# A change to a kernel

A Trainium2 kernel in raw Bass. Each change is traced through the code before it is run; then its result is given, and at the end why.

## The inputs

From the reference program:

~~~python
D_MODEL = 1024
BATCH = 1
SEQ = 1024
DEPTH = 1
CHUNK = 64
N_Q_HEADS = 8
N_KV_HEADS = 2
GQA_GROUP = N_Q_HEADS // N_KV_HEADS
HEAD_DIM = 64
ATT_WIDTH = N_Q_HEADS * HEAD_DIM
ATT_KV_WIDTH = N_KV_HEADS * HEAD_DIM
WINDOW = 128
BAND_CHUNKS = WINDOW // CHUNK
ROPE_THETA = 10000.0
DN_HEADS = 4
DN_HEAD_DIM = 128
DN_WIDTH = DN_HEADS * DN_HEAD_DIM
DN_QKV = 3 * DN_WIDTH
CONV_K = 4
D_FF = 4 * D_MODEL
N_BRANCHES = 2
IN_SPLITS = (ATT_WIDTH, ATT_KV_WIDTH, ATT_KV_WIDTH, DN_QKV, DN_HEADS, DN_HEADS, DN_WIDTH, N_BRANCHES * D_MODEL)
IN_COLS = int(sum(IN_SPLITS))
SPLIT_POINTS = tuple(int(v) for v in np.cumsum(IN_SPLITS)[:-1])
DEEPNORM_ALPHA = (2 * DEPTH) ** 0.25
DEEPNORM_BETA = (8 * DEPTH) ** -0.25
LN_EPS = 1e-5
RMS_EPS = 1e-6
kernel_name = "hybrid_swa_sink_gated_deltanet_deepnorm"
_drawn_inputs = setup_inputs
def setup_inputs(seed: int = 0) -> dict:
    key = jax.random.key(seed)
    ks = jax.random.split(key, 16)
    L = DEPTH
    nrm = jax.random.normal
    x = nrm(ks[0], (BATCH, SEQ, D_MODEL), jnp.float32)
    w_in = nrm(ks[1], (L, D_MODEL, IN_COLS), jnp.float32) * D_MODEL ** -0.5
    attn_sink = nrm(ks[2], (L, N_Q_HEADS), jnp.float32) * 0.5
    conv_w = nrm(ks[3], (L, CONV_K, DN_QKV), jnp.float32) * CONV_K ** -0.5
    a_log = jnp.log(jax.random.uniform(ks[4], (L, DN_HEADS), jnp.float32, minval=1.0, maxval=16.0))
    dt = jnp.exp(jax.random.uniform(ks[5], (L, DN_HEADS), jnp.float32, minval=math.log(1e-3), maxval=math.log(1e-1)))
    dt_bias = dt + jnp.log(-jnp.expm1(-dt))
    dn_norm_w = 1.0 + 0.1 * nrm(ks[6], (L, DN_HEAD_DIM), jnp.float32)
    w_branch_attn = nrm(ks[7], (L, ATT_WIDTH, D_MODEL), jnp.float32) * ATT_WIDTH ** -0.5
    w_branch_dn = nrm(ks[8], (L, DN_WIDTH, D_MODEL), jnp.float32) * DN_WIDTH ** -0.5
    w_out = nrm(ks[9], (L, D_MODEL, D_MODEL), jnp.float32) * (D_MODEL ** -0.5) * DEEPNORM_BETA
    ln1_g = 1.0 + 0.1 * nrm(ks[10], (L, D_MODEL), jnp.float32)
    ln1_b = 0.02 * nrm(ks[11], (L, D_MODEL), jnp.float32)
    w_up = nrm(ks[12], (L, D_MODEL, D_FF), jnp.float32) * D_MODEL ** -0.5
    w_down = nrm(ks[13], (L, D_FF, D_MODEL), jnp.float32) * (D_FF ** -0.5) * DEEPNORM_BETA
    ln2_g = 1.0 + 0.1 * nrm(ks[14], (L, D_MODEL), jnp.float32)
    ln2_b = 0.02 * nrm(ks[15], (L, D_MODEL), jnp.float32)
    return {'x': x, 'w_in': w_in, 'attn_sink': attn_sink, 'conv_w': conv_w, 'a_log': a_log, 'dt_bias': dt_bias, 'dn_norm_w': dn_norm_w, 'w_branch_attn': w_branch_attn, 'w_branch_dn': w_branch_dn, 'w_out': w_out, 'ln1_g': ln1_g, 'ln1_b': ln1_b, 'w_up': w_up, 'w_down': w_down, 'ln2_g': ln2_g, 'ln2_b': ln2_b}
def setup_inputs(seed=0):
    import zlib
    import numpy as np
    out = dict(_drawn_inputs(seed))
    spreads = {}
    factors = {'attn_sink': 8.0, 'a_log': 3.564, 'dn_norm_w': 3.307, 'ln1_b': 2.714, 'ln2_b': 2.878}
    for name, (base, spread) in spreads.items():
        noise = np.random.default_rng([zlib.crc32(name.encode()), seed]).standard_normal(out[name].shape)
        drawn = base * np.exp(spread * noise) if base else spread * noise
        out[name] = __import__('jax').numpy.asarray(drawn.astype(out[name].dtype))
    for name, factor in factors.items():
        out[name] = (out[name] * factor).astype(out[name].dtype)
    return out
~~~

## The kernel

This version passes the check below. Parts that the changes do not touch are left out, as marked.

~~~python
from contextlib import ExitStack
import numpy as np
import concourse.bass as bass
from concourse import mybir
F32 = mybir.dt.float32
F32R = mybir.dt.float32r
I32 = mybir.dt.int32
ALU = mybir.AluOpType
ACT = mybir.ActivationFunctionType
AX = mybir.AxisListType.X
P = 128
D = 1024
S = 1024
KT = D // P
NT = S // P
HALF = S // 2
CH = 64
HD = 64
NH = 4
FF = 4 * D
N_DN, N_DZ, N_Q, N_K, N_GATE = 12, 4, 4, 1, 16
B_Q = N_DN
B_K = B_Q + N_Q
B_DZ = B_K + N_K
B_GATE = B_DZ + N_DZ
N_PARK = B_GATE + N_GATE
B_BR = N_PARK
B_OUT = B_BR + KT
B_FFN = B_OUT + KT
NG = FF // (4 * P)
N_BLOCKS = B_FFN + 8 * NG
PAD = CH
AVW = P + 2 * NH
ALPHA = 2.0 ** 0.25
LN_EPS, RMS_EPS = 1e-5, 1e-6
QSCALE = float(P) ** -0.5
SSCALE = float(HD) ** -0.5
BIG = 1e30
MAGIC = float(0x5F3759DF)
G_RAW, G_CUM, G_BETA, G_NBEG, G_EG, G_EGL, G_SDE, G_SDO, G_MASK = 0, 4, 8, 12, 16, 20, 24, 28, 32
NV = 36
C_ID, C_UB, C_MU, C_ML, C_LV, C_ONE = 0, 1, 2, 3, 4, 10
NC = 11
KB = 1024
SLOT_KB = [160, 168, 64, 72, 184, 176, 80, 88]
RING2_KB = [176, 184]
def constants():
# ... lines 48 to 68 left out
def hybrid_block(nc, A, out):
    with ExitStack() as ctx:
        base = 16512
        def at(name, kb, shape, dt=F32, extra=0):
            return nc.alloc_sbuf_tensor_at(name, shape, dt, offset=base + kb * KB + extra)
        def sem(name):
            return ctx.enter_context(nc.semaphore(name))
        park = nc.dram_tensor("park", [N_PARK, P, PAD + S], F32, kind="Internal").ap()
        vpark = nc.dram_tensor("vpark", [PAD + S, P], F32, kind="Internal").ap()
        xh = at("xh", 0, [P, KT, S], F32R)
# ... lines 79 to 141 left out
        acc = at("acc", 0, [P, NT, 2, D])
        hff = at("hff", 0, [P, NT, 2, 2, HALF], F32R)
        x1 = at("x1", 96, [P, NT, 2, KT, P], F32R)
        lngb = at("lngb", 152, [P, 2, D])
        xres = [at(f"xres{t}", 96 + 8 * t, [P, D])[:, :] for t in range(NT - 1)] + [at("xres7", 200, [P, D], extra=512)[:, :]]
        ln2gb = at("ln2gb", 96, [P, 2, D])
        fin = [at(f"fin{i}", 104, [P, D], extra=4096 * i) for i in range(NT)]
        ring2h = [at(f"ring2h{s}", RING2_KB[s], [P, KT, P], F32R) for s in range(2)]
        ring2l = [at(f"ring2l{s}", RING2_KB[s] + 4, [P, KT, P], F32R) for s in range(2)]
        slh = [at(f"slh{s}", SLOT_KB[s], [P, KT, P], F32R) for s in range(8)]
        sll = [at(f"sll{s}", SLOT_KB[s] + 4, [P, KT, P], F32R) for s in range(8)]
        raw = [at(f"raw{s}", 192 + 4 * s, [P, KT * P]) for s in range(2)]
        cst = at("cst", 200, [P, NC, P])
        G = at("G", 200, [P, NT, NV], extra=5632)
# ... lines 156 to 180 left out
        bst = at("bst", 200, [P, NT, 2, 6], extra=4608)
        bmv = at("bmv", 200, [P, NT, 2], extra=4992)
        lva, lrs, lnt, nmr = [at(name, 200, [P, NT], extra=5056 + 32 * i) for i, name in enumerate(("lva", "lrs", "lnt", "nmr"))]
        relu = [at(f"relu{i}", 200, [P, HALF], extra=512 + 2048 * i) for i in range(2)]
        ps = [ctx.enter_context(nc.psum_tensor(f"ps{i}", [P, 512], F32)) for i in range(8)]
# ... lines 186 to 193 left out
        w_raw_in = [sem(f"w_raw_in{i}") for i in range(2)]
        w_hi = sem("w_hi")
        w_ready = sem("w_ready")
        uni_mm = sem("uni_mm")
        uni_out = sem("uni_out")
        x_in = [sem(f"x_in{i}") for i in range(NT)]
# ... lines 200 to 287 left out
        out_used = sem("out_used")
        oz_mm = sem("oz_mm")
        z_ok = sem("z_ok")
        xr_in = [sem(f"xr_in{i}") for i in range(8)]
        gb_in = sem("gb_in")
        zz_ok = sem("zz_ok")
        x1_ok = sem("x1_ok")
        x1t_mm = sem("x1t_mm")
        x1h_ok = sem("x1h_ok")
        x1l_ok = sem("x1l_ok")
        up_mm = sem("up_mm")
        rl_ok = sem("rl_ok")
        hf_ok = sem("hf_ok")
        hh_ok = sem("hh_ok")
        hl_ok = sem("hl_ok")
        dn_mm = sem("dn_mm")
        acc_ok = sem("acc_ok")
        fin_pool = sem("fin_pool")
        fin_dve = sem("fin_dve")
        fin_g = sem("fin_g")
        st_ok = sem("st_ok")
        nrm_ok = sem("nrm_ok")
        g_ok = sem("g_ok")
        w_hi_act = sem("w_hi_act")
        gb2_in = sem("gb2_in")
        res_out = sem("res_out")
# ... lines 314 to 317 left out
        def _(sp):
# ... lines 319 to 412 left out
            for t in range(NT):
# ... lines 414 to 416 left out
                sp.dma_start(xres[t], A["x"][t * P:(t + 1) * P, :]).then_inc(xr_in[t], 16)
            load_w(B_FFN, B_FFN % 2)
            load_w(B_FFN + 1, (B_FFN + 1) % 2)
            for n in range(B_FFN + 2, B_FFN + 8):
                load_w(n, n % 2)
            with sp.Fori(1, NG) as g:
                for j in range(8):
                    load_w(8 * g + (B_FFN + j), (B_FFN + j) % 2)
            sp.wait_ge(up_mm, 8 * NG - 4)
            sp.dma_start(ln2gb[:, :, :], A["ln2"]).then_inc(gb2_in, 16)
            def store(t):
                sp.dma_start(out[t * P:(t + 1) * P, :], fin[t][:, :]).then_inc(res_out, 16)
            for t in range(6):
                if t < 4:
                    sp.wait_ge(fin_pool, t + 1)
                else:
                    sp.wait_ge(fin_dve, t - 3)
                store(t)
            t = NT - 1
            for n in range(2):
                sp.wait_ge(fin_dve, n + 3)
                sp.dma_start(out[t * P:(t + 1) * P, n * 512:(n + 1) * 512], fin[t][:, n * 512:(n + 1) * 512]).then_inc(res_out, 16)
            sp.wait_ge(fin_pool, 5)
            store(6)
# ... lines 441 to 447 left out
        def _(pool):
            def split(m, rawslot, hi, lo, n=None):
# ... lines 450 to 455 left out
                pool.tensor_tensor(lo[:, :, :], src, hi[:, :, :].bitcast(F32), ALU.subtract).then_inc(w_ready, 1)
            def split_lo(rawslot, hi, lo, u):
                src = raw[rawslot][:, :].rearrange("p (k c) -> p k c", k=KT)
                pool.wait_ge(w_hi_act, u + 1)
                pool.tensor_tensor(lo[:, :, :], src, hi[:, :, :].bitcast(F32), ALU.subtract).then_inc(w_ready, 1)
# ... lines 461 to 519 left out
            for j in range(8):
                split_lo((B_FFN + j) % 2, slh[j], sll[j], j)
            with pool.Fori(1, NG) as g:
                for j in range(4):
                    pool.wait_ge(up_mm, 8 * g + (j - 3))
                    split(4 * g + (B_FFN + j) // 2, (B_FFN + j) % 2, slh[j], sll[j], 4 * g + (B_FFN - 4 + j))
                for j in range(4, 8):
                    split_lo((B_FFN + j) % 2, slh[j], sll[j], 4 * g + j)
            pool.wait_ge(gb2_in, 16)
            for i, t in enumerate((0, 1, 2, 3, 6)):
                pool.wait_ge(nrm_ok, t + NT + 1)
                pool.tensor_tensor(fin[t][:, :], fin[t][:, :], ln2gb[:, 0, :], ALU.mult).then_inc(fin_g, 1)
                pool.wait_ge(fin_g, i + 1)
                pool.tensor_tensor(fin[t][:, :], fin[t][:, :], ln2gb[:, 1, :], ALU.add).then_inc(fin_pool, 1)
        @block.scalar
        def _(act):
# ... lines 536 to 728 left out
            def norm(t, dst, base):
                act.wait_ge(st_ok, base + t + 1)
                act.activation(dst, acc[:, t, 0, :], ACT.Identity, bias=nmr[:, t:t + 1], scale=lrs[:, t:t + 1]).then_inc(nrm_ok, 1)
            def x1_hi(t):
                for n in range(2):
                    act.wait_ge(x1t_mm, 2 * t + n + 1)
                    cp(x1[:, t, 0, 4 * n:4 * n + 4, :], hv(ps[4 + 2 * (t % 2) + n])).then_inc(x1h_ok, 1)
            def acc_start(t):
                act.wait_ge(x1_ok, t + 1)
                act.activation(acc[:, t, 0, :], acc[:, t, 1, :], ACT.Copy, scale=ALPHA).then_inc(zz_ok, 1)
            def w_hi_part(g, j):
                if isinstance(g, int) and g == 0:
                    if j < 7:
                        act.wait_ge(out_used, j + 1)
                    else:
                        act.wait_ge(oz_mm, 2 * NT)
                elif j == 4:
                    act.wait_ge(dn_mm, 16 * g)
                n = B_FFN + j
                act.wait_ge(w_raw_in[n % 2], 64 * g + 16 * (n // 2) + 16)
                cp(slh[j][:, :, :], raw[n % 2][:, :].rearrange("p (k c) -> p k c", k=KT)).then_inc(w_hi_act, 1)
            for t in range(4):
                norm(t, acc[:, t, 1, :], 0)
            norm(4, acc[:, 4, 1, :], 0)
            norm(5, acc[:, 5, 1, :], 0)
            x1_hi(0)
            acc_start(0)
            x1_hi(1)
            x1_hi(2)
            w_hi_part(0, 0)
            w_hi_part(0, 1)
            x1_hi(3)
            norm(6, acc[:, 6, 1, :], 0)
            w_hi_part(0, 2)
            w_hi_part(0, 3)
            x1_hi(4)
            norm(7, acc[:, 7, 1, :], 0)
            acc_start(1)
            acc_start(2)
            acc_start(3)
            def ffn_up(g, h, after=None):
                blocks = h == (0 if isinstance(g, int) else 1)
                if blocks:
                    w_hi_part(g, 4)
                    w_hi_part(g, 5)
                for f in range(4):
                    u = 8 * g + (4 * h + f)
                    act.wait_ge(up_mm, u + 1)
                    if not (isinstance(u, int) and u < 2):
                        act.wait_ge(hl_ok, u - 1)
                    act.activation(relu[f % 2][:, :], ps[f][:, :], ACT.Relu).then_inc(rl_ok, 1)
                    act.wait_ge(hf_ok, u + 1)
                    cp(hff[:, 4 * h + f, 1, 0, :], relu[f % 2][:, :]).then_inc(hh_ok, 1)
                    if after:
                        after(f)
                    if blocks and f in (1, 2):
                        w_hi_part(g, 5 + f)
            def rest_hi(f):
                for t in {1: (5, 6), 2: (7,)}.get(f, ()):
                    x1_hi(t)
            act.wait_ge(z_ok, 2 * NT)
            ffn_up(0, 0, rest_hi)
            for t in range(4, NT):
                acc_start(t)
            ffn_up(0, 1)
            with act.Fori(1, NG) as g:
                ffn_up(g, 0)
                ffn_up(g, 1)
            for t in range(NT):
                norm(t, fin[t][:, :], NT)
        @block.vector
        def _(dve):
# ... lines 801 to 1004 left out
            PER = 34
# ... lines 1006 to 1039 left out
            def combine(t):
                dve.wait_ge(xr_in[t], 16)
# ... lines 1042 to 1080 left out
            def ffn_up(g, h, after=None):
                for f in range(4):
                    u = 8 * g + (4 * h + f)
                    dve.wait_ge(rl_ok, u + 1)
                    r = relu[f % 2][:, :]
                    tt(r, r, r, ALU.mult).then_inc(hf_ok, 1)
                    dve.wait_ge(hh_ok, u + 1)
                    tt(hff[:, 4 * h + f, 1, 1, :], r, hff[:, 4 * h + f, 1, 0, :].bitcast(F32), ALU.subtract).then_inc(hl_ok, 1)
                    if after:
                        after(f)
            def add_down(g, h, i):
                t, n = 4 * h + i // 2, i % 2
                if isinstance(g, int) and g == 0 and n == 0:
                    dve.wait_ge(zz_ok, t + 1)
                dve.wait_ge(dn_mm, 16 * g + (8 * h + i + 1))
                a = acc[:, t, 0, n * 512:(n + 1) * 512]
                tt(a, a, ps[4 + i % 4][:, :], ALU.add).then_inc(acc_ok, 1)
            def ffn_down(g, h):
                for i in range(8):
                    add_down(g, h, i)
            def rest_lo(f):
                for t in {1: (5, 6), 2: (7,)}.get(f, ()):
                    x1_lo(t)
            ffn_up(0, 0, rest_lo)
            ffn_up(0, 1)
            ffn_down(0, 0)
            with dve.Fori(1, NG - 1) as g:
                ffn_up(g, 0)
                ffn_down(g - 1, 1)
                ffn_up(g, 1)
                ffn_down(g, 0)
            def stats2(t):
                dve.wait_ge(acc_ok, 16 * (NG - 1) + 2 * t + 2)
                stats(t)
            def scale2(t, cols):
                r = fin[t][:, cols]
                dve.wait_ge(nrm_ok, NT + t + 1)
                if t == 4:
                    dve.wait_ge(gb2_in, 16)
                chain(tt(r, r, ln2gb[:, 0, cols], ALU.mult))
                tt(r, r, ln2gb[:, 1, cols], ALU.add).then_inc(fin_dve, 1)
            ffn_up(NG - 1, 0)
            ffn_down(NG - 2, 1)
            ffn_up(NG - 1, 1)
            for t in range(4):
                add_down(NG - 1, 0, 2 * t)
                add_down(NG - 1, 0, 2 * t + 1)
                stats2(t)
            deviation(0, 4)
            for t in range(4, NT):
                add_down(NG - 1, 1, 2 * t - 8)
                if t == 6:
                    scale2(4, slice(0, D))
                add_down(NG - 1, 1, 2 * t - 7)
                stats2(t)
                if t < 6:
                    deviation(t, t + 1)
            deviation(6, 8)
            scale2(5, slice(0, D))
            scale2(7, slice(0, 512))
            scale2(7, slice(512, D))
        @block.tensor
        def _(pe):
# ... lines 1144 to 1460 left out
            def ffn_up(g, h, after=None):
                for f in range(4):
                    u = 8 * g + (4 * h + f)
                    if h == 0:
                        pe.wait_ge(w_ready, 8 * g + (B_FFN + f + 1))
                    if isinstance(g, int) and g == 0 and h == 0:
                        pe.wait_ge(z_ok, 14 if f < 2 else 16)
                        pe.wait_ge(x1l_ok, 8)
                    else:
                        pe.wait_ge(rl_ok, u - 3)
                    if h == 1 and isinstance(g, int) and g == 0:
                        pe.wait_ge(x1l_ok, 16)
                    for k in range(KT):
                        hs = slice(4 * h, 4 * h + 4)
                        last = three(ps[f][:, :].rearrange("p (t s) -> p t s", t=4), slh[f][:, k, :], sll[f][:, k, :],
                                     x1[:, hs, 0, k, :], x1[:, hs, 1, k, :], k == 0, k == KT - 1)
                    last.then_inc(up_mm, 1)
                    if after:
                        after(f)
            def ffn_down(g, h):
                for i in range(8):
                    t, n = i // 2, i % 2
                    ns = slice(n * 512, (n + 1) * 512)
                    if i == 0:
                        pe.wait_ge(hl_ok, 8 * g + (4 * h + 4))
                    if isinstance(g, int) and g == 0 and h == 0 and i < 4:
                        pe.wait_ge(x1l_ok, 16)
                    else:
                        pe.wait_ge(acc_ok, 16 * g + (8 * h + i - 3))
                    for f in range(4):
                        if h == 0 and i == 0:
                            pe.wait_ge(w_ready, 8 * g + (B_FFN + f + 5))
                        hh = hff[:, 4 * h + f, 1, 0, t * P:(t + 1) * P]
                        hl = hff[:, 4 * h + f, 1, 1, t * P:(t + 1) * P]
                        last = three(ps[4 + i % 4][:, :], hh, hl, wh[4 + f][:, ns], wl[4 + f][:, ns], f == 0, f == 3)
                    last.then_inc(dn_mm, 1)
            def rest_t(f):
                for t in {1: (5, 6), 2: (7,)}.get(f, ()):
                    x1_t(t)
            ffn_up(0, 0, rest_t)
            ffn_up(0, 1)
            ffn_down(0, 0)
            with pe.Fori(1, NG) as g:
                ffn_up(g, 0)
                ffn_down(g - 1, 1)
                ffn_up(g, 1)
                ffn_down(g, 0)
            ffn_down(NG - 1, 1)
_SPLITS = dict(aq=(0, 512), ak=(512, 640), av=(640, 768), dn=(768, 2304), beta=(2304, 2308), da=(2308, 2312), dz=(2312, 2824), gate=(2824, 4872))
def kernel(x, w_in, attn_sink, conv_w, a_log, dt_bias, dn_norm_w, w_branch_attn, w_branch_dn, w_out, ln1_g, ln1_b, w_up, w_down, ln2_g, ln2_b):
# ... lines 1511 to 1517 left out
    cols = np.concatenate([col["dn"], col["aq"][:, pair], col["ak"], col["dz"], col["gate"],
                           np.concatenate([f(w_branch_attn)[0][pair], f(w_branch_dn)[0]], 0)], 1)
    def col_blocks(m):
        return m.reshape(KT, P, -1, P).transpose(2, 1, 0, 3).reshape(-1, P, KT * P)
    up = col_blocks(f(w_up)[0])
    down = f(w_down)[0].reshape(FF // P, P, D)
    ffn = np.concatenate([np.concatenate([up[4 * g:4 * g + 4], down[4 * g:4 * g + 4]]) for g in range(NG)])
    wblk = np.concatenate([col_blocks(cols), f(w_out)[0].reshape(KT, P, D), ffn])
# ... lines 1526 to 1539 left out
    ins = {k: nc.dram_tensor("in_" + k, list(v.shape), mybir.dt.from_np(v.dtype), kind="ExternalInput").ap() for k, v in arrays.items()}
    out = nc.dram_tensor("out_x", [S, D], F32, kind="ExternalOutput").ap()
# ... lines 1542 to 1545 left out
~~~

## The check

Each version is built for the chip and then run in the instruction-level simulator with its race detector on. The run must end, and the outputs must be finite and agree with the reference within bounds. A version can fail by a data race, a semaphore race, a deadlock, NaN or inf, wrong values, a read of memory that it has not written, or a refusal by the build. The simulator fills memory that was never written with NaN and refuses most reads of bytes that still belong to an earlier tile.

## Change 1, to the kernel above

~~~diff
--- before.py
+++ after.py
@@ -28,7 +28,12 @@
 B_OUT = B_BR + KT
 B_FFN = B_OUT + KT
 NG = FF // (4 * P)
-N_BLOCKS = B_FFN + 8 * NG
+NF = FF // P
+NP = NF // 2
+Q_A11, Q_A12, Q_A22, Q_S1, Q_S2, Q_S3, Q_S4, Q_A21 = range(8)
+PASSES = [(Q_A11, "B11"), (Q_S1, "T1"), (Q_S3, "T3"), (Q_S2, "T2"), (Q_A12, "B21"), (Q_S4, "B22"), (Q_A22, "T4")]
+RAW_OF_PASS = ["B11", "B12", "B22", None, "B21", None, None]
+NSR, NTR = 5, 4
 PAD = CH
 AVW = P + 2 * NH
 ALPHA = 2.0 ** 0.25
@@ -44,6 +49,8 @@
 KB = 1024
 SLOT_KB = [160, 168, 64, 72, 184, 176, 80, 88]
 RING2_KB = [176, 184]
+B11_KB = [192, 194, 196, 198] + [64 + 2 * i for i in range(12)]
+Z_KB = [160 + 4 * t for t in range(8)]
 def constants():
     i = np.arange(P)
     same = (i[:, None] // CH) == (i[None, :] // CH)
@@ -75,6 +82,8 @@
             return ctx.enter_context(nc.semaphore(name))
         park = nc.dram_tensor("park", [N_PARK, P, PAD + S], F32, kind="Internal").ap()
         vpark = nc.dram_tensor("vpark", [PAD + S, P], F32, kind="Internal").ap()
+        xpark = nc.dram_tensor("xpark", [NT, P, D], F32, kind="Internal").ap()
+        hpark = nc.dram_tensor("hpark", [NP, P, 7, HALF], F32, kind="Internal").ap()
         xh = at("xh", 0, [P, KT, S], F32R)
         xl = at("xl", 32, [P, KT, S], F32R)
         xraw = at("xraw", 64, [P, KT, S])
@@ -140,12 +149,24 @@
         gtb = [at(f"gtb{q}", 84, [P, S], extra=8192 * q) for q in range(2)]
         mg = at("mg", 0, [P, NT, 2, KT, P], F32R)
         acc = at("acc", 0, [P, NT, 2, D])
-        hff = at("hff", 0, [P, NT, 2, 2, HALF], F32R)
+        hq = [at(f"hq{e}", 16 * e, [P, 8, HALF]) for e in range(2)]
         x1 = at("x1", 96, [P, NT, 2, KT, P], F32R)
         lngb = at("lngb", 152, [P, 2, D])
         xres = [at(f"xres{t}", 96 + 8 * t, [P, D])[:, :] for t in range(NT - 1)] + [at("xres7", 200, [P, D], extra=512)[:, :]]
+        wraw = [at(f"wraw{s_}", SLOT_KB[s_] + 4, [P, KT, P]) for s_ in range(8)]
+        S_KB = [32, 36, 40, 44, 88]
+        sraw = [at(f"sraw{s_}", kb, [P, HALF]) for s_, kb in enumerate(S_KB)]
+        slow = [at(f"slow{s_}", kb, [P, HALF], F32R) for s_, kb in enumerate(S_KB)]
+        shi = [at(f"shi{s_}", kb, [P, HALF], F32R, extra=2048) for s_, kb in enumerate(S_KB)]
+        traw = [at(f"traw{s_}", 48 + 4 * s_, [P, HALF]) for s_ in range(NTR)]
+        tlow = [at(f"tlow{s_}", 48 + 4 * s_, [P, HALF], F32R) for s_ in range(NTR)]
+        thi = [at(f"thi{s_}", 48 + 4 * s_, [P, HALF], F32R, extra=2048) for s_ in range(NTR)]
+        down = {"B11": [at(f"b11_{i}", kb, [P, HALF]) for i, kb in enumerate(B11_KB)],
+                "B12": [at(f"b12_{i}", 2 * i, [P, HALF]) for i in range(NP)],
+                "B22": [at(f"b22_{i}", 96 + 2 * i, [P, HALF]) for i in range(NP)],
+                "B21": [at(f"b21_{i}", 128 + 2 * i, [P, HALF]) for i in range(NP)]}
+        zt = [at(f"zt{t}", kb, [P, D]) for t, kb in enumerate(Z_KB)]
         ln2gb = at("ln2gb", 96, [P, 2, D])
-        fin = [at(f"fin{i}", 104, [P, D], extra=4096 * i) for i in range(NT)]
         ring2h = [at(f"ring2h{s}", RING2_KB[s], [P, KT, P], F32R) for s in range(2)]
         ring2l = [at(f"ring2l{s}", RING2_KB[s] + 4, [P, KT, P], F32R) for s in range(2)]
         slh = [at(f"slh{s}", SLOT_KB[s], [P, KT, P], F32R) for s in range(8)]
@@ -181,7 +202,6 @@
         bst = at("bst", 200, [P, NT, 2, 6], extra=4608)
         bmv = at("bmv", 200, [P, NT, 2], extra=4992)
         lva, lrs, lnt, nmr = [at(name, 200, [P, NT], extra=5056 + 32 * i) for i, name in enumerate(("lva", "lrs", "lnt", "nmr"))]
-        relu = [at(f"relu{i}", 200, [P, HALF], extra=512 + 2048 * i) for i in range(2)]
         ps = [ctx.enter_context(nc.psum_tensor(f"ps{i}", [P, 512], F32)) for i in range(8)]
         A0, A1, T0, C0, C1, O0 = ps[2:8]
         hv = lambda bank: bank[:, :].rearrange("p (h d) -> p h d", h=NH)
@@ -288,27 +308,34 @@
         out_used = sem("out_used")
         oz_mm = sem("oz_mm")
         z_ok = sem("z_ok")
-        xr_in = [sem(f"xr_in{i}") for i in range(8)]
         gb_in = sem("gb_in")
-        zz_ok = sem("zz_ok")
         x1_ok = sem("x1_ok")
         x1t_mm = sem("x1t_mm")
         x1h_ok = sem("x1h_ok")
         x1l_ok = sem("x1l_ok")
+        up_in = [sem(f"up_in{i}") for i in range(8)]
+        up_hi = sem("up_hi")
+        up_w = sem("up_w")
         up_mm = sem("up_mm")
         rl_ok = sem("rl_ok")
-        hf_ok = sem("hf_ok")
-        hh_ok = sem("hh_ok")
-        hl_ok = sem("hl_ok")
-        dn_mm = sem("dn_mm")
-        acc_ok = sem("acc_ok")
-        fin_pool = sem("fin_pool")
-        fin_dve = sem("fin_dve")
-        fin_g = sem("fin_g")
+        hsq_ok = sem("hsq_ok")
+        hs_ok = sem("hs_ok")
+        xp_out = sem("xp_out")
+        h_out = [sem(f"h_out{i}") for i in range(2)]
+        dn_ld = [sem(f"dn_ld{i}") for i in range(NSR)]
+        zx_in = sem("zx_in")
+        sh_ok = sem("sh_ok")
+        th_ok = sem("th_ok")
+        ta_ok = sem("ta_ok")
+        sl_ok = sem("sl_ok")
+        tl_ok = sem("tl_ok")
+        dstep = sem("dstep")
+        dtile = sem("dtile")
+        fl_ok = sem("fl_ok")
+        ln2_ok = sem("ln2_ok")
         st_ok = sem("st_ok")
         nrm_ok = sem("nrm_ok")
         g_ok = sem("g_ok")
-        w_hi_act = sem("w_hi_act")
         gb2_in = sem("gb2_in")
         res_out = sem("res_out")
         cb0_ok = sem("cb0_ok")
@@ -414,30 +441,73 @@
                 if t == NT - 1:
                     sp.wait_ge(mg_l, 2 * KT)
                     sp.dma_start(lngb[:, :, :], A["ln1"]).then_inc(gb_in, 16)
-                sp.dma_start(xres[t], A["x"][t * P:(t + 1) * P, :]).then_inc(xr_in[t], 16)
-            load_w(B_FFN, B_FFN % 2)
-            load_w(B_FFN + 1, (B_FFN + 1) % 2)
-            for n in range(B_FFN + 2, B_FFN + 8):
-                load_w(n, n % 2)
-            with sp.Fori(1, NG) as g:
-                for j in range(8):
-                    load_w(8 * g + (B_FFN + j), (B_FFN + j) % 2)
-            sp.wait_ge(up_mm, 8 * NG - 4)
+                sp.dma_start(xres[t], A["x"][t * P:(t + 1) * P, :]).then_inc(x_in[t], 16)
+            def store_x1(t):
+                sp.wait_ge(x1_ok, t + 1)
+                sp.dma_start(xpark[t, :, :], acc[:, t, 1, :]).then_inc(xp_out, 16)
+            def load_up(n):
+                j = n % 8
+                if n < 7:
+                    sp.wait_ge(out_used, n + 1)
+                elif n == 7:
+                    sp.wait_ge(oz_mm, 2 * NT)
+                else:
+                    sp.wait_ge(up_mm, 4 * ((n - 8) // 2) + 3 + n % 2)
+                blk = B_FFN + 8 * (n // 4) + n % 4
+                sp.dma_start(wraw[j][:, :, :].rearrange("p k c -> p (k c)"), A["wblk"][blk, :, :]).then_inc(up_in[j], 16)
+            def store_h(q):
+                e = q % 2
+                sp.wait_ge(hsq_ok, 4 * q + 4)
+                sp.dma_start(hpark[q, :, 0:3, :], hq[e][:, 0:3, :]).then_inc(h_out[e], 16)
+                sp.wait_ge(hs_ok, q + 1)
+                sp.dma_start(hpark[q, :, 3:7, :], hq[e][:, 3:7, :]).then_inc(h_out[e], 16)
+            for t in range(6):
+                store_x1(t)
+            for n in range(4):
+                load_up(n)
+            store_x1(6)
+            for n in range(4, 8):
+                load_up(n)
+            store_x1(7)
+            for q in range(NP):
+                for n in (2 * q + 8, 2 * q + 9):
+                    if n < NF:
+                        load_up(n)
+                store_h(q)
+            def down_block(kind, i):
+                f, half = 2 * i + (kind[1] == "2"), int(kind[2]) - 1
+                return A["wblk"][B_FFN + 8 * (f // 4) + 4 + f % 4, :, half * HALF:(half + 1) * HALF]
+            def load_step(n):
+                j, i = divmod(n, NP)
+                kind, s = RAW_OF_PASS[j], n % NSR
+                if n == 4:
+                    sp.wait_ge(up_mm, 4 * NP)
+                if n >= NSR:
+                    sp.wait_ge(dstep, n - NSR + 1)
+                if n < NP:
+                    sp.wait_ge(h_out[i % 2], 32 * (i // 2 + 1))
+                if n == NP:
+                    sp.wait_ge(h_out[0], 16 * NP)
+                    sp.wait_ge(h_out[1], 16 * NP)
+                sp.dma_start(sraw[s][:, :], hpark[i, :, PASSES[j][0], :]).then_inc(dn_ld[s], 16)
+                if kind is not None:
+                    sp.dma_start(down[kind][i][:, :], down_block(kind, i)).then_inc(dn_ld[s], 16)
+            for n in range(7 * NP):
+                load_step(n)
+                if n == NP - 3:
+                    sp.wait_ge(xp_out, 16 * NT)
+                    for t in range(NT):
+                        sp.dma_start(zt[t][:, :], xpark[t, :, :]).then_inc(zx_in, 16)
+            sp.wait_ge(dstep, 5 * NP)
+            sp.wait_ge(tl_ok, 6 * NP)
             sp.dma_start(ln2gb[:, :, :], A["ln2"]).then_inc(gb2_in, 16)
-            def store(t):
-                sp.dma_start(out[t * P:(t + 1) * P, :], fin[t][:, :]).then_inc(res_out, 16)
-            for t in range(6):
-                if t < 4:
-                    sp.wait_ge(fin_pool, t + 1)
-                else:
-                    sp.wait_ge(fin_dve, t - 3)
-                store(t)
+            for t in range(NT - 1):
+                sp.wait_ge(ln2_ok, 2 * t + 2)
+                sp.dma_start(out[t * P:(t + 1) * P, :], zt[t][:, :]).then_inc(res_out, 16)
             t = NT - 1
             for n in range(2):
-                sp.wait_ge(fin_dve, n + 3)
-                sp.dma_start(out[t * P:(t + 1) * P, n * 512:(n + 1) * 512], fin[t][:, n * 512:(n + 1) * 512]).then_inc(res_out, 16)
-            sp.wait_ge(fin_pool, 5)
-            store(6)
+                sp.wait_ge(ln2_ok, 2 * t + n + 1)
+                sp.dma_start(out[t * P:(t + 1) * P, n * 512:(n + 1) * 512], zt[t][:, n * 512:(n + 1) * 512]).then_inc(res_out, 16)
             sp.wait_ge(res_out, 16 * (NT + 1))
             for q in range(2):
                 sp.wait_ge(dn_out[q], 8 * N_DN)
@@ -453,10 +523,6 @@
                 src = raw[rawslot][:, :].rearrange("p (k c) -> p k c", k=KT)
                 pool.tensor_copy(hi[:, :, :], src).then_inc(w_hi, 1)
                 pool.wait_ge(w_hi, n + 1)
-                pool.tensor_tensor(lo[:, :, :], src, hi[:, :, :].bitcast(F32), ALU.subtract).then_inc(w_ready, 1)
-            def split_lo(rawslot, hi, lo, u):
-                src = raw[rawslot][:, :].rearrange("p (k c) -> p k c", k=KT)
-                pool.wait_ge(w_hi_act, u + 1)
                 pool.tensor_tensor(lo[:, :, :], src, hi[:, :, :].bitcast(F32), ALU.subtract).then_inc(w_ready, 1)
             split(0, 0, ring2h[0], ring2l[0])
             split(0, 1, ring2h[1], ring2l[1])
@@ -517,20 +583,6 @@
             for t in range(4):
                 pool.wait_ge(g_ok, t + 1)
                 pool.tensor_tensor(acc[:, t, 1, :], acc[:, t, 1, :], lngb[:, 1, :], ALU.add).then_inc(x1_ok, 1)
-            for j in range(8):
-                split_lo((B_FFN + j) % 2, slh[j], sll[j], j)
-            with pool.Fori(1, NG) as g:
-                for j in range(4):
-                    pool.wait_ge(up_mm, 8 * g + (j - 3))
-                    split(4 * g + (B_FFN + j) // 2, (B_FFN + j) % 2, slh[j], sll[j], 4 * g + (B_FFN - 4 + j))
-                for j in range(4, 8):
-                    split_lo((B_FFN + j) % 2, slh[j], sll[j], 4 * g + j)
-            pool.wait_ge(gb2_in, 16)
-            for i, t in enumerate((0, 1, 2, 3, 6)):
-                pool.wait_ge(nrm_ok, t + NT + 1)
-                pool.tensor_tensor(fin[t][:, :], fin[t][:, :], ln2gb[:, 0, :], ALU.mult).then_inc(fin_g, 1)
-                pool.wait_ge(fin_g, i + 1)
-                pool.tensor_tensor(fin[t][:, :], fin[t][:, :], ln2gb[:, 1, :], ALU.add).then_inc(fin_pool, 1)
         @block.scalar
         def _(act):
             cp = lambda o_, i_: act.activation(o_, i_, ACT.Copy)
@@ -726,76 +778,65 @@
                 for h in range(2):
                     act.wait_ge(mg_a, 2 * c + h + 1)
                     cp(mg[:, 4 * h:4 * h + 4, 0, c, :], gta[q][:, h * HALF:(h + 1) * HALF].rearrange("p (t s) -> p t s", t=4)).then_inc(mg_h, 1)
-            def norm(t, dst, base):
-                act.wait_ge(st_ok, base + t + 1)
-                act.activation(dst, acc[:, t, 0, :], ACT.Identity, bias=nmr[:, t:t + 1], scale=lrs[:, t:t + 1]).then_inc(nrm_ok, 1)
+            def norm(t):
+                act.wait_ge(st_ok, t + 1)
+                act.activation(acc[:, t, 1, :], acc[:, t, 0, :], ACT.Identity, bias=nmr[:, t:t + 1], scale=lrs[:, t:t + 1]).then_inc(nrm_ok, 1)
             def x1_hi(t):
                 for n in range(2):
                     act.wait_ge(x1t_mm, 2 * t + n + 1)
                     cp(x1[:, t, 0, 4 * n:4 * n + 4, :], hv(ps[4 + 2 * (t % 2) + n])).then_inc(x1h_ok, 1)
-            def acc_start(t):
-                act.wait_ge(x1_ok, t + 1)
-                act.activation(acc[:, t, 0, :], acc[:, t, 1, :], ACT.Copy, scale=ALPHA).then_inc(zz_ok, 1)
-            def w_hi_part(g, j):
-                if isinstance(g, int) and g == 0:
-                    if j < 7:
-                        act.wait_ge(out_used, j + 1)
-                    else:
-                        act.wait_ge(oz_mm, 2 * NT)
-                elif j == 4:
-                    act.wait_ge(dn_mm, 16 * g)
-                n = B_FFN + j
-                act.wait_ge(w_raw_in[n % 2], 64 * g + 16 * (n // 2) + 16)
-                cp(slh[j][:, :, :], raw[n % 2][:, :].rearrange("p (k c) -> p k c", k=KT)).then_inc(w_hi_act, 1)
+            def up_split(n):
+                act.wait_ge(up_in[n % 8], 16 * (n // 8) + 16)
+                cp(slh[n % 8][:, :, :], wraw[n % 8][:, :, :]).then_inc(up_hi, 1)
             for t in range(4):
-                norm(t, acc[:, t, 1, :], 0)
-            norm(4, acc[:, 4, 1, :], 0)
-            norm(5, acc[:, 5, 1, :], 0)
+                norm(t)
+            norm(4)
+            norm(5)
             x1_hi(0)
-            acc_start(0)
             x1_hi(1)
             x1_hi(2)
-            w_hi_part(0, 0)
-            w_hi_part(0, 1)
+            up_split(0)
+            up_split(1)
             x1_hi(3)
-            norm(6, acc[:, 6, 1, :], 0)
-            w_hi_part(0, 2)
-            w_hi_part(0, 3)
+            norm(6)
+            up_split(2)
+            up_split(3)
             x1_hi(4)
-            norm(7, acc[:, 7, 1, :], 0)
-            acc_start(1)
-            acc_start(2)
-            acc_start(3)
-            def ffn_up(g, h, after=None):
-                blocks = h == (0 if isinstance(g, int) else 1)
-                if blocks:
-                    w_hi_part(g, 4)
-                    w_hi_part(g, 5)
-                for f in range(4):
-                    u = 8 * g + (4 * h + f)
-                    act.wait_ge(up_mm, u + 1)
-                    if not (isinstance(u, int) and u < 2):
-                        act.wait_ge(hl_ok, u - 1)
-                    act.activation(relu[f % 2][:, :], ps[f][:, :], ACT.Relu).then_inc(rl_ok, 1)
-                    act.wait_ge(hf_ok, u + 1)
-                    cp(hff[:, 4 * h + f, 1, 0, :], relu[f % 2][:, :]).then_inc(hh_ok, 1)
-                    if after:
-                        after(f)
-                    if blocks and f in (1, 2):
-                        w_hi_part(g, 5 + f)
-            def rest_hi(f):
-                for t in {1: (5, 6), 2: (7,)}.get(f, ()):
-                    x1_hi(t)
-            act.wait_ge(z_ok, 2 * NT)
-            ffn_up(0, 0, rest_hi)
-            for t in range(4, NT):
-                acc_start(t)
-            ffn_up(0, 1)
-            with act.Fori(1, NG) as g:
-                ffn_up(g, 0)
-                ffn_up(g, 1)
-            for t in range(NT):
-                norm(t, fin[t][:, :], NT)
+            norm(7)
+            def up_relu(q, j):
+                u = 4 * q + j
+                act.wait_ge(up_mm, u + 1)
+                if j == 0 and q >= 2:
+                    act.wait_ge(h_out[q % 2], 32 * (q // 2))
+                act.activation(hq[q % 2][:, (Q_A11, Q_A12, Q_A21, Q_A22)[j], :], ps[j][:, :], ACT.Relu).then_inc(rl_ok, 1)
+            for q in range(NP):
+                for j in range(4):
+                    if q == 0 and j == 0:
+                        act.wait_ge(xp_out, 16 * 4)
+                    up_relu(q, j)
+                    if q == 0 and j < 3:
+                        for t in ((5, 6), (7,), ())[j]:
+                            x1_hi(t)
+                    if j >= 2:
+                        n = 2 * q + 2 + j
+                        if n < NF:
+                            up_split(n)
+            def down_hi(n):
+                j, i = divmod(n, NP)
+                s, m = n % NSR, n % NTR
+                loads = sum(2 if RAW_OF_PASS[k // NP] else 1 for k in range(s, n + 1, NSR))
+                act.wait_ge(dn_ld[s], 16 * loads)
+                cp(shi[s][:, :], sraw[s][:, :]).then_inc(sh_ok, 1)
+                kind = PASSES[j][1]
+                if n >= NTR:
+                    act.wait_ge(dstep, n - NTR + 1)
+                if kind[0] == "T":
+                    act.wait_ge(ta_ok, sum(PASSES[k // NP][1][0] == "T" for k in range(n + 1)))
+                src = traw[m] if kind in ("T1", "T4") else down[{"T3": "B12", "T2": "B12"}.get(kind, kind)][i]
+                cp(thi[m][:, :], src[:, :]).then_inc(th_ok, 1)
+            act.wait_ge(up_mm, 4 * NP)
+            for n in range(7 * NP):
+                down_hi(n)
         @block.vector
         def _(dve):
             done = {"n": 0, "base": 0}
@@ -1038,7 +1079,7 @@
                 dve.scalar_tensor_tensor(out=nmr[:, a:b], in0=bmv[:, a:b, 0], scalar=-1.0, in1=lrs[:, a:b],
                                          op0=ALU.mult, op1=ALU.mult).then_inc(st_ok, b - a)
             def combine(t):
-                dve.wait_ge(xr_in[t], 16)
+                dve.wait_ge(x_in[t], 32)
                 for n in range(2):
                     dve.wait_ge(oz_mm, 2 * t + n + 1)
                     bank = 2 * t + n if t < 4 else 2 * (t % 2) + n
@@ -1078,67 +1119,130 @@
                     x1_lo({5: 0, 6: 3, 7: 4}[t])
                 scale1(t)
                 offset1(t)
-            def ffn_up(g, h, after=None):
-                for f in range(4):
-                    u = 8 * g + (4 * h + f)
-                    dve.wait_ge(rl_ok, u + 1)
-                    r = relu[f % 2][:, :]
-                    tt(r, r, r, ALU.mult).then_inc(hf_ok, 1)
-                    dve.wait_ge(hh_ok, u + 1)
-                    tt(hff[:, 4 * h + f, 1, 1, :], r, hff[:, 4 * h + f, 1, 0, :].bitcast(F32), ALU.subtract).then_inc(hl_ok, 1)
-                    if after:
-                        after(f)
-            def add_down(g, h, i):
-                t, n = 4 * h + i // 2, i % 2
-                if isinstance(g, int) and g == 0 and n == 0:
-                    dve.wait_ge(zz_ok, t + 1)
-                dve.wait_ge(dn_mm, 16 * g + (8 * h + i + 1))
-                a = acc[:, t, 0, n * 512:(n + 1) * 512]
-                tt(a, a, ps[4 + i % 4][:, :], ALU.add).then_inc(acc_ok, 1)
-            def ffn_down(g, h):
-                for i in range(8):
-                    add_down(g, h, i)
-            def rest_lo(f):
-                for t in {1: (5, 6), 2: (7,)}.get(f, ()):
-                    x1_lo(t)
-            ffn_up(0, 0, rest_lo)
-            ffn_up(0, 1)
-            ffn_down(0, 0)
-            with dve.Fori(1, NG - 1) as g:
-                ffn_up(g, 0)
-                ffn_down(g - 1, 1)
-                ffn_up(g, 1)
-                ffn_down(g, 0)
-            def stats2(t):
-                dve.wait_ge(acc_ok, 16 * (NG - 1) + 2 * t + 2)
-                stats(t)
-            def scale2(t, cols):
-                r = fin[t][:, cols]
-                dve.wait_ge(nrm_ok, NT + t + 1)
-                if t == 4:
-                    dve.wait_ge(gb2_in, 16)
-                chain(tt(r, r, ln2gb[:, 0, cols], ALU.mult))
-                tt(r, r, ln2gb[:, 1, cols], ALU.add).then_inc(fin_dve, 1)
-            ffn_up(NG - 1, 0)
-            ffn_down(NG - 2, 1)
-            ffn_up(NG - 1, 1)
-            for t in range(4):
-                add_down(NG - 1, 0, 2 * t)
-                add_down(NG - 1, 0, 2 * t + 1)
-                stats2(t)
-            deviation(0, 4)
+            def up_lo(n):
+                dve.wait_ge(up_hi, n + 1)
+                tt(sll[n % 8][:, :, :], wraw[n % 8][:, :, :], slh[n % 8][:, :, :].bitcast(F32), ALU.subtract).then_inc(up_w, 1)
+            def up_square(q, j):
+                r = hq[q % 2][:, (Q_A11, Q_A12, Q_A21, Q_A22)[j], :]
+                dve.wait_ge(rl_ok, 4 * q + j + 1)
+                tt(r, r, r, ALU.mult).then_inc(hsq_ok, 1)
+            def up_sums(q):
+                h = lambda k: hq[q % 2][:, k, :]
+                dve.wait_ge(hsq_ok, 4 * q + 4)
+                chain(tt(h(Q_S1), h(Q_A21), h(Q_A22), ALU.subtract))
+                tt(h(Q_S3), h(Q_A11), h(Q_A21), ALU.subtract)
+                chain(tt(h(Q_S2), h(Q_S1), h(Q_A11), ALU.subtract))
+                tt(h(Q_S4), h(Q_S2), h(Q_A12), ALU.add).then_inc(hs_ok, 1)
+            for n in range(4):
+                up_lo(n)
+            for q in range(NP):
+                for j in range(4):
+                    up_square(q, j)
+                    if q == 0 and j < 3:
+                        for t in ((5, 6), (7,), ())[j]:
+                            x1_lo(t)
+                    if j >= 2:
+                        n = 2 * q + 2 + j
+                        if n < NF:
+                            up_lo(n)
+                up_sums(q)
+            def t_add(n):
+                j, i = divmod(n, NP)
+                kind, m = PASSES[j][1], n % NTR
+                b = lambda k: down[k][i][:, :]
+                if n >= NTR and kind in ("T1", "T4"):
+                    dve.wait_ge(dstep, n - NTR + 1)
+                if kind == "T1":
+                    s = n % NSR
+                    dve.wait_ge(dn_ld[s], 16 * sum(2 if RAW_OF_PASS[k // NP] else 1 for k in range(s, n + 1, NSR)))
+                    tt(traw[m][:, :], b("B11"), b("B12"), ALU.add).then_inc(ta_ok, 1)
+                elif kind == "T3":
+                    s = n % NSR
+                    dve.wait_ge(dn_ld[s], 16 * sum(2 if RAW_OF_PASS[k // NP] else 1 for k in range(s, n + 1, NSR)))
+                    tt(b("B12"), b("B12"), b("B22"), ALU.add).then_inc(ta_ok, 1)
+                elif kind == "T2":
+                    tt(b("B12"), b("B12"), b("B11"), ALU.add).then_inc(ta_ok, 1)
+                elif kind == "T4":
+                    tt(traw[m][:, :], b("B12"), b("B21"), ALU.add).then_inc(ta_ok, 1)
+            def down_lo(n):
+                j, i = divmod(n, NP)
+                s, m = n % NSR, n % NTR
+                kind = PASSES[j][1]
+                dve.wait_ge(sh_ok, n + 1)
+                tt(slow[s][:, :], sraw[s][:, :], shi[s][:, :].bitcast(F32), ALU.subtract).then_inc(sl_ok, 1)
+                src = traw[m] if kind in ("T1", "T4") else down[{"T3": "B12", "T2": "B12"}.get(kind, kind)][i]
+                dve.wait_ge(th_ok, n + 1)
+                tt(tlow[m][:, :], src[:, :], thi[m][:, :].bitcast(F32), ALU.subtract).then_inc(tl_ok, 1)
+            quad = lambda t, k: zt[t + 4 * (k > 2)][:, (0, HALF)[k % 2 == 0]:][:, 0:HALF]
+            Z11, Z12, Z21, Z22 = 1, 2, 3, 4
+            TERMS = [((Z11, ALU.add), (Z12, ALU.subtract), (Z21, ALU.add), (Z22, ALU.subtract)),
+                     ((Z12, ALU.add), (Z22, ALU.add)),
+                     ((Z21, ALU.add), (Z22, ALU.subtract)),
+                     ((Z12, ALU.subtract), (Z21, ALU.add), (Z22, ALU.subtract)),
+                     ((Z11, ALU.add),), ((Z12, ALU.add),), ((Z21, ALU.add),)]
+            def flush(j, t, k):
+                quadrant, op = TERMS[j][k]
+                z = quad(t, quadrant)
+                bank = ps[4 * (j % 2) + t][:, :]
+                if t == 0 and k == 0:
+                    if j < 6:
+                        dve.wait_ge(dstep, NP * (j + 1))
+                    if j == 0:
+                        dve.wait_ge(zx_in, 16 * NT)
+                    else:
+                        dve.wait_ge(fl_ok, 4 * sum(len(x) for x in TERMS[:j]))
+                if j == 6:
+                    dve.wait_ge(dtile, t + 1)
+                if j == 0:
+                    dve.scalar_tensor_tensor(out=z, in0=z, scalar=ALPHA, in1=bank, op0=ALU.mult, op1=op).then_inc(fl_ok, 1)
+                else:
+                    tt(z, z, bank, op).then_inc(fl_ok, 1)
+            N_FLUSH = 4 * sum(len(x) for x in TERMS)
+            def half_stats(t, n):
+                dve.bn_stats(bst[:, t, n, :], zt[t][:, n * HALF:(n + 1) * HALF])
+            def deviation2(a, b):
+                for t in range(a, b):
+                    ins = dve.bn_aggr(bmv[:, t, :], bst[:, t, :, :].rearrange("p a b -> p (a b)"))
+                chain(ins)
+                chain(dve.tensor_scalar(lva[:, a:b], bmv[:, a:b, 1], LN_EPS, None, ALU.add))
+                newton(lva[:, a:b], lrs[:, a:b], lnt[:, a:b])
+            def finish(t, parts=((0, D),)):
+                for a, b in parts:
+                    z = zt[t][:, a:b]
+                    chain(dve.scalar_tensor_tensor(out=z, in0=z, scalar=bmv[:, t, 0:1], in1=ln2gb[:, 0, a:b], op0=ALU.subtract, op1=ALU.mult))
+                    dve.scalar_tensor_tensor(out=z, in0=z, scalar=lrs[:, t:t + 1], in1=ln2gb[:, 1, a:b], op0=ALU.mult, op1=ALU.add).then_inc(ln2_ok, 2 // len(parts))
+            n_steps = 7 * NP
+            todo = []
+            for n in range(n_steps):
+                j, i = divmod(n, NP)
+                if n == 0:
+                    t_add(0)
+                if n + 1 < n_steps:
+                    t_add(n + 1)
+                down_lo(n)
+                if j:
+                    terms = len(TERMS[j - 1])
+                    if i < 4 * terms:
+                        flush(j - 1, i // terms, i % terms)
+                if j == 6:
+                    if i == 4:
+                        dve.wait_ge(fl_ok, N_FLUSH - 4)
+                        for t in range(4):
+                            half_stats(t, 0)
+                            half_stats(t, 1)
+                    if i == 6:
+                        for t in range(4, NT):
+                            half_stats(t, 1)
+                        deviation2(0, 4)
+                        dve.wait_ge(gb2_in, 16)
+                    if 8 <= i < 12:
+                        finish(i - 8)
             for t in range(4, NT):
-                add_down(NG - 1, 1, 2 * t - 8)
-                if t == 6:
-                    scale2(4, slice(0, D))
-                add_down(NG - 1, 1, 2 * t - 7)
-                stats2(t)
-                if t < 6:
-                    deviation(t, t + 1)
-            deviation(6, 8)
-            scale2(5, slice(0, D))
-            scale2(7, slice(0, 512))
-            scale2(7, slice(512, D))
+                flush(6, t - 4, 0)
+                dve.wait_ge(fl_ok, N_FLUSH - 7 + t)
+                chain(dve.bn_stats(bst[:, t, 0, :], zt[t][:, 0:HALF]))
+                deviation2(t, t + 1)
+                finish(t, ((0, D),) if t < NT - 1 else ((0, HALF), (HALF, D)))
         @block.tensor
         def _(pe):
             mm = pe.matmul
@@ -1458,54 +1562,53 @@
             x1_t(2)
             out_tile(7, lambda: x1_t(3))
             x1_t(4)
-            def ffn_up(g, h, after=None):
-                for f in range(4):
-                    u = 8 * g + (4 * h + f)
-                    if h == 0:
-                        pe.wait_ge(w_ready, 8 * g + (B_FFN + f + 1))
-                    if isinstance(g, int) and g == 0 and h == 0:
-                        pe.wait_ge(z_ok, 14 if f < 2 else 16)
-                        pe.wait_ge(x1l_ok, 8)
-                    else:
-                        pe.wait_ge(rl_ok, u - 3)
-                    if h == 1 and isinstance(g, int) and g == 0:
+            def up(q, j):
+                h, f = j // 2, 2 * q + j % 2
+                if h == 0:
+                    pe.wait_ge(up_w, f + 1)
+                if q == 0:
+                    pe.wait_ge(z_ok, 14 if j < 2 else 16)
+                    pe.wait_ge(x1l_ok, 8 if h == 0 else 16)
+                else:
+                    pe.wait_ge(rl_ok, 4 * q + j - 3)
+                hs = slice(4 * h, 4 * h + 4)
+                for k in range(KT):
+                    last = three(ps[j][:, :].rearrange("p (t s) -> p t s", t=4), slh[f % 8][:, k, :], sll[f % 8][:, k, :],
+                                 x1[:, hs, 0, k, :], x1[:, hs, 1, k, :], k == 0, k == KT - 1)
+                last.then_inc(up_mm, 1)
+            for q in range(NP):
+                for j in range(4):
+                    up(q, j)
+                    if q == 0 and j < 3:
+                        for t in ((5, 6), (7,), ())[j]:
+                            x1_t(t)
+            def product(n, t, first, final):
+                bank = ps[4 * (n // NP % 2) + t]
+                s, m = n % NSR, n % NTR
+                ts = slice(t * P, (t + 1) * P)
+                return three(bank[:, :], shi[s][:, ts], slow[s][:, ts], thi[m][:, :], tlow[m][:, :], first, final)
+            n_fl = [0, 16, 24, 32, 44, 48, 52]
+            def operands(n):
+                pe.wait_ge(sl_ok, n + 1)
+                pe.wait_ge(tl_ok, n + 1)
+            for n in range(7 * NP - NTR):
+                j, i = divmod(n, NP)
+                operands(n)
+                if i == 0:
+                    if j == 0:
+                        pe.wait_ge(rl_ok, 4 * NP)
                         pe.wait_ge(x1l_ok, 16)
-                    for k in range(KT):
-                        hs = slice(4 * h, 4 * h + 4)
-                        last = three(ps[f][:, :].rearrange("p (t s) -> p t s", t=4), slh[f][:, k, :], sll[f][:, k, :],
-                                     x1[:, hs, 0, k, :], x1[:, hs, 1, k, :], k == 0, k == KT - 1)
-                    last.then_inc(up_mm, 1)
-                    if after:
-                        after(f)
-            def ffn_down(g, h):
-                for i in range(8):
-                    t, n = i // 2, i % 2
-                    ns = slice(n * 512, (n + 1) * 512)
-                    if i == 0:
-                        pe.wait_ge(hl_ok, 8 * g + (4 * h + 4))
-                    if isinstance(g, int) and g == 0 and h == 0 and i < 4:
-                        pe.wait_ge(x1l_ok, 16)
-                    else:
-                        pe.wait_ge(acc_ok, 16 * g + (8 * h + i - 3))
-                    for f in range(4):
-                        if h == 0 and i == 0:
-                            pe.wait_ge(w_ready, 8 * g + (B_FFN + f + 5))
-                        hh = hff[:, 4 * h + f, 1, 0, t * P:(t + 1) * P]
-                        hl = hff[:, 4 * h + f, 1, 1, t * P:(t + 1) * P]
-                        last = three(ps[4 + i % 4][:, :], hh, hl, wh[4 + f][:, ns], wl[4 + f][:, ns], f == 0, f == 3)
-                    last.then_inc(dn_mm, 1)
-            def rest_t(f):
-                for t in {1: (5, 6), 2: (7,)}.get(f, ()):
-                    x1_t(t)
-            ffn_up(0, 0, rest_t)
-            ffn_up(0, 1)
-            ffn_down(0, 0)
-            with pe.Fori(1, NG) as g:
-                ffn_up(g, 0)
-                ffn_down(g - 1, 1)
-                ffn_up(g, 1)
-                ffn_down(g, 0)
-            ffn_down(NG - 1, 1)
+                    elif j >= 2:
+                        pe.wait_ge(fl_ok, n_fl[j - 1])
+                for t in range(4):
+                    last = product(n, t, i == 0, i == NP - 1)
+                last.then_inc(dstep, 1)
+            for n in range(7 * NP - NTR, 7 * NP):
+                operands(n)
+            for t in range(4):
+                for n in range(7 * NP - NTR, 7 * NP):
+                    last = product(n, t, False, n == 7 * NP - 1)
+                last.then_inc(dtile, 1)
 _SPLITS = dict(aq=(0, 512), ak=(512, 640), av=(640, 768), dn=(768, 2304), beta=(2304, 2308), da=(2308, 2312), dz=(2312, 2824), gate=(2824, 4872))
 def kernel(x, w_in, attn_sink, conv_w, a_log, dt_bias, dn_norm_w, w_branch_attn, w_branch_dn, w_out, ln1_g, ln1_b, w_up, w_down, ln2_g, ln2_b):
     import concourse.bacc as bacc
~~~

### Trace

1. The diff in order.
- Constants: NF=32, NP=16, seven PASSES, NSR=5, NTR=4, B11_KB, Z_KB.
- DRAM: `xpark` [8,P,1024] and `hpark` [16,P,7,512].
- SBUF: hq0/hq1 at 0 and 16 KB; wraw over the `sll` bytes; sraw/slow/shi at 32, 36, 40, 44, 88; traw/tlow/thi at 48 to 64; b11 at 192 to 200 and 64 to 88; b12 at 0 to 32; b22 at 96 to 128; b21 at 128 to 160; zt at 160 to 192. `hff`, `fin` and `relu` go.
- Semaphores: xr_in is folded into x_in (level 32); new up_*, hsq_ok, hs_ok, xp_out, h_out[2], dn_ld[5], zx_in, sh/th/ta/sl/tl_ok, dstep, dtile, fl_ok and ln2_ok.
- SP: parks x1, loads up weights, stores h, loads steps, loads zt and ln2gb, stores out.
- Pool: FFN work removed.
- Act: up_split, up_relu, down_hi.
- DVE: up_lo, squares, sums, t_add, down_lo, flush, LN2.
- PE: 64 up groups, then 112 product steps over banks 0-3 and 4-7 by pass parity.

2. Algebra. P0=A11·B11, P1=S1·T1, P2=S3·T3, P3=S2·T2, P4=A12·B21, P5=S4·B22, P6=A22·T4. With S1=A21-A22, S2=S1-A11 and S4=S2+A12, Z12 = -P0+P1-P3+P5 reduces to A11·B12+A12·B22. Z22 = -P0+P1-P2-P3 reduces to A21·B12+A22·B22. Z11=P0+P4 is the required sum. TERMS carries these signs, so the values are sound here.

3. Up weights. n=8 reuses slot 0 after `4 * ((n - 8) // 2) + 3 + n % 2` = 3. Block f=0 is used by j=0 and j=2, and j=2 is the third up_mm. n=9 waits 4, for j=3. n=31 waits 48, and f=23 belongs to q=11, j=3, number 48. Each up_in[j] has one load outstanding. `up_lo` subtracts in place over wraw, at identical addresses.

4. Can the up phase deadlock? Loads 0..3 follow stores 0..5, which need x1_ok 6. Act does norms 0..5 before up_split(0). store_x1(6) needs norm(6), which follows up_split(1), and load 1 is already issued by then. Act does up_split(4) and (5) after up_relu(0,2) and (0,3). PE for q=1 waits up_w 3 and 4, satisfied by loads 2 and 3. No cycle is visible; the pieces of x1_ok produced between lines 1042 and 1080 are left out.

5. h buffers. q=2 waits `h_out[q % 2]` ≥ 32, exactly both stores of q=0; the stores of q=2 come only after that relu, so no other increment can meet 32. The last level is 16*16=256, eight q times 32. `store_h` waits hsq_ok 4q+4 and hs_ok q+1. S3 has no own wait, but the chained S2 stands between it and the increment on S4. This semaphore is sound.

6. Step loads. Slot s reloads after dstep n-4, which follows the previous use of its dn_ld. n=111 waits 107, and PE gives dstep up to 108. Act for n=111 waits dstep 108, which is met. The final four steps use slots 3, 4, 0, 1 and t slots 0..3, all distinct. T1's first add, n=16, waits dstep 13; DVE has finished down_lo(14), enough for dstep 15.

7. Banks. Pass 2 reuses banks 0-3 after fl_ok 16 (pass 0: four terms times four); pass 3 after 24, pass 4 after 32, pass 5 after 44, pass 6 after 48. These agree with TERMS. Pass 0 waits rl_ok 64 and pass 1 waits nothing beyond the x1l_ok 16 already met, so banks 4-7 are free of x1 transposes.

8. ln2gb at 96 to 104 overlaps b22_0..3. B22's own pass is n=80..95, and `sp.wait_ge(tl_ok, 6 * NP)` closes it. x1 also lies there, and b22 loads from n=32 come after up_mm 64.

9. xp_out. Each `store_x1(t)` adds 16 to one semaphore. Act waits `act.wait_ge(xp_out, 16 * 4)` before the first relu writes hq[0] over acc[0] and acc[1]; q=1 writes acc[2] and acc[3] with no further xp_out wait. The intent is that stores 0..3 are done. Which stores can be in flight?

10. SP issues stores 0..5 before load_up(0), and Act has passed up_split(0), which waits for that load. So at the wait at least six stores, 96 increments, have been issued, and stores 6 and 7 may be too. Nothing requires store 4's increments to follow the observation of 64. The Trainium skill's page on DMA says each engine posts its own +1 and that completion is not FIFO per issuing engine; two DMAs in flight on one semaphore can meet a level before the earlier has landed. For example, engines 0..9 may finish six stores (60) and the others contribute 4: level 64 is reached with stores 0..3 incomplete on several engines. A later up_relu(0,3) could then overwrite acc[0,1] at 4 to 8 KB while store 0 still reads it.

11. Is there another closing wait? Act waits up_mm and up_in before it, none of which covers store 0's read. A completed later descriptor on the same queue does imply that the earlier reads on that engine finished, per the DMA page. That helps for load data: up_in[0] full, issued after stores 0..5, suggests their reads ended if the same sixteen engines serve both. It helps the bytes on silicon, yet the wait at 64 remains one that different increments can meet. The semaphore ambiguity is not removed.

12. Related places. sraw1 at 36 overwrites acc[4,1] at 36 to 40, and load_step(1) comes before `sp.wait_ge(xp_out, 16 * NT)` at n=13. thi1 and tlow1 at 52 to 56 cover acc[6,1], also before it. These rest on the same read-order property through h_out, not on xp_out. The level 128 itself is the full total and sound; zx_in at 128 likewise.

13. Other semaphores. x_in[t] ≥ 32 is the total of two loads; whether the first 16 were always observed before the second load lies in omitted lines. The per-tile x_in and former xr_in show why xp_out stands out: it is the only new DMA counter read at a middle level with later increments unconstrained.

14. Weighing. Algebra, slots, banks and the ends of loops agree. The certain structural fault is xp_out at 64 with at least 96 issued, on every schedule, and it precedes the possible overwrites of step 12. If the detector takes one queue's DMAs as ordered, the version would pass. The forecast is a semaphore race at that wait.

Verdict before the run: it fails with a semaphore race (chance of passing: 33 in 100).

### Result

The version deadlocked.

~~~text
DeadlockException: Deadlock detected!
simulate(): machine quiescent with 7 timeline(s) still parked — deadlock:
  Core 0: DVE waits for SP, SP waits for PE, PE waits for DVE.
  The program has branches, so an instruction said to be still to come may never run.
  Core 0: DVE is stuck at I-5354 (EventSemaphore, just before kernel.py:1166): gb2_in (Sem248) is 0 and must be >= 16. SP I-1026 (DMACopy, kernel.py:503) would add 16, but comes 5 instructions after I-1017, where SP is stuck.
  Core 0: SP is stuck at I-1017 (DMACopy, kernel.py:492): dstep (Sem241) is 103 and must be >= 104. PE I-11487 (Matmult, kernel.py:1252) would add 1, but comes 12 instructions after I-11475, where PE is stuck; 4 more instructions would add to it.
  Core 0: PE is stuck at I-11475 (EventSemaphore, just before kernel.py:1250): sl_ok (Sem239) is 103 and must be >= 104. DVE I-5357 (TensorTensor, kernel.py:1172) would add 1, but comes 2 instructions after I-5354, where DVE is stuck; 8 more instructions would add to it.
  Core 0: PL is stuck at I-11614 (EventSemaphore, just after kernel.py:585): barrier_Pool_Activation_PE_DVE_SP_gather (Sem96) is 0 and must be >= 4. ACT I-11605 (Drain, just after kernel.py:588) would add 1, but comes 23 instructions after I-2926, where ACT is stuck; 3 more instructions would add to it.
  Core 0: ACT is stuck at I-2926 (Activation, kernel.py:588): ta_ok (Sem238) is 56 and must be >= 57. DVE I-5355 (TensorTensor, kernel.py:1166) would add 1, but comes 1 instruction after I-5354, where DVE is stuck; 7 more instructions would add to it.
~~~

## Trying a fix

The run shows a circular wait that the trace missed. DVE completes `down_lo(102)`, then in pass 6 at i=6 waits `gb2_in` for 16. SP issues the `ln2gb` load only after every `load_step`; it stands in `load_step(108)`, which needs dstep 104. PE has counted steps 0 to 102 and wants sl_ok 104, from `down_lo(103)`, behind the DVE's wait. ACT's ta_ok 57 is likewise behind it. The change placed the load after the loop. It must be issued while steps remain, once b22_0 to b22_3 are dead; tl_ok 96 proves that. After `load_step(100)`, whose dstep 96 already implies it, suits both and keeps the DVE's early LN2 work. Separately, steps 9 to 11 hold: `xp_out` 64 is ambiguous, so ACT should wait for all eight stores.

~~~diff
--- before.py
+++ after.py
@@ -499,7 +499,7 @@
                     for t in range(NT):
                         sp.dma_start(zt[t][:, :], xpark[t, :, :]).then_inc(zx_in, 16)
-            sp.wait_ge(dstep, 5 * NP)
-            sp.wait_ge(tl_ok, 6 * NP)
-            sp.dma_start(ln2gb[:, :, :], A["ln2"]).then_inc(gb2_in, 16)
+                if n == 6 * NP + 4:
+                    sp.wait_ge(tl_ok, 6 * NP)
+                    sp.dma_start(ln2gb[:, :, :], A["ln2"]).then_inc(gb2_in, 16)
             for t in range(NT - 1):
                 sp.wait_ge(ln2_ok, 2 * t + 2)
@@ -813,5 +813,5 @@
                 for j in range(4):
                     if q == 0 and j == 0:
-                        act.wait_ge(xp_out, 16 * 4)
+                        act.wait_ge(xp_out, 16 * NT)
                     up_relu(q, j)
                     if q == 0 and j < 3:
~~~

SP can reach step 100 with dstep 96, before the DVE's wait after step 102, so `gb2_in` no longer depends on later work. The b22 bytes have had their last readers at tl_ok 96. The full xp_out total is reachable: ACT has done norm(7), and the SP's up loads before store 7 need no relu. It also closes step 12's overwrites. The risk is a fault in the LN2 tail, which never ran, or in left-out helper lines. Chance of passing: 77 in 100.

The patched version passed the check.

The run confirms that issuing `ln2gb` inside the load loop ends the circular wait; the patched version was not run on a chip. The `xp_out` hunk was not tested alone and adds more order than needed. The tries' "`xp_out` 64 is ambiguous" is false: a full `up_in[0]` already implies the 96 increments of stores 0 to 5. The hunk gives up the overlap of stores 6 and 7 with the first relu. Step 12's overwrites were already closed by the waits for `up_in[0]` and `up_in[4]`.

## Why change 1 failed

The rule that decides comes from the code: each queue runs in order, so a wait deadlocks when its increment stands behind a wait that needs work after it. Before the change the SP loaded `ln2gb` after all weight loads and `sp.wait_ge(up_mm, 8 * NG - 4)`, and none of their waits needed work that stood behind a wait for `gb2_in`. A chip would hang too, since the Trainium skill's page on debugging hangs names unsatisfiable semaphore waits as a cause.

The trace in hindsight. Step 8 failed. It quoted `sp.wait_ge(tl_ok, 6 * NP)` and checked only that the bytes of `ln2gb` were free, assuming that SP would reach the line in time. No step visited `dve.wait_ge(gb2_in, 16)` at n = 102. Step 6 computed that load 111 waits for dstep 107; setting that beside a DVE stopped before `down_lo(103)` would have shown the cycle. Step 4 looked for deadlock in the up phase alone, and step 14's "the ends of loops agree" had not been checked for the LN2 tail.

Step 14 called the `xp_out` wait at 64 a certain fault "on every schedule". The failing version ran far past that wait and reported no race there. Act waits for the full `up_in[0]` beforehand, on a load issued after stores 0 to 5. With 128 partitions each of these DMAs uses sixteen engines, so by the read-order rule of the Trainium skill's DMA page the reads of those stores have ended, as step 11 half conceded. The same page says that a semaphore increment lands only after every earlier write from its engine, so `xp_out` has received the 96 increments when Act reaches the wait. Step 10's overwrite of `acc[0,1]` under store 0 and step 11's "none of which covers store 0's read" and "The semaphore ambiguity is not removed" were therefore false, and the tries wrongly accepted them. Step 14's "the version would pass" was false too, since the deadlock does not depend on how the detector orders DMAs.

To carry over. When a load is queued behind a loop of slot-throttled loads, compute the consumer counts which the remaining loads wait for, and check that the engine awaiting the late load can still produce them while it is stopped at that wait.
